# A change to a kernel

A Trainium2 kernel in raw Bass. Each change is traced through the code before it is run; then its result is given, and at the end why.

## The inputs

From the reference program:

~~~python
D_MODEL = 1024
BATCH = 1
SEQ = 512
DEPTH = 2
DEC_BATCH = 8
DEC_SEQ = 16
PAST_LEN = 512
CHUNK = 64
N_EVEN = (DEPTH + 1) // 2
N_ODD = DEPTH // 2
HEAD_DIM = 64
MIX_WIDTH = D_MODEL
FOX_WIDTH = MIX_WIDTH // 2
FOX_HEADS = FOX_WIDTH // HEAD_DIM
RW_WIDTH = MIX_WIDTH - FOX_WIDTH
RW_HEADS = RW_WIDTH // HEAD_DIM
W_LORA = 64
A_LORA = 64
G_LORA = 128
FOX_COLS = 3 * FOX_WIDTH + FOX_HEADS
RW_OFF_W = 3 * RW_WIDTH
RW_OFF_A = RW_OFF_W + W_LORA
RW_OFF_G = RW_OFF_A + A_LORA
RW_COLS = RW_OFF_G + G_LORA
EVEN_IN = FOX_COLS + RW_COLS
Q_BLOCK = 128
GM_CHUNK = 128
GM_GROUPS = 8
GM_WIDTH = D_MODEL
GM_GDIM = GM_WIDTH // GM_GROUPS
D_FF = 2816
FFN_RES_SCALE = 0.5
RMS_EPS = 1e-6
LN_EPS = 1e-5
GN_EPS = 64e-5
kernel_name = 'fox_rwkv7_gmlp_streaming_step'
~~~

The reference program's inputs, by name, type and shape:

~~~text
x_prompt: float32 [1, 512, 1024]
x_sample: float32 [8, 16, 1024]
cache_fox_k: float32 [1, 8, 512, 8, 64]
cache_fox_v: float32 [1, 8, 512, 8, 64]
cache_fox_logf: float32 [1, 8, 512, 8]
state_rwkv: float32 [1, 8, 8, 64, 64]
state_rwkv_shift: float32 [1, 8, 1, 1792]
norm_g: float32 [2, 6, 1024]
ffn_w_in: float32 [2, 2, 1024, 5632]
ffn_w_out: float32 [2, 2, 2816, 1024]
even_w_in: float32 [1, 1024, 3336]
fox_bf: float32 [1, 8]
rw_mu: float32 [1, 1792]
rw_w0: float32 [1, 512]
rw_w2: float32 [1, 64, 512]
rw_a0: float32 [1, 512]
rw_a2: float32 [1, 64, 512]
rw_g2: float32 [1, 128, 512]
rw_kk: float32 [1, 512]
rw_ka: float32 [1, 512]
rw_rk: float32 [1, 8, 64]
rw_ln_g: float32 [1, 512]
rw_ln_b: float32 [1, 512]
even_w_out: float32 [1, 1024, 1024]
gm_w_in: float32 [1, 1024, 2048]
gm_ln_g: float32 [1, 1024]
gm_ln_b: float32 [1, 1024]
gm_w_s: float32 [1, 8, 128, 128]
gm_b_s: float32 [1, 8, 128]
gm_w_out: float32 [1, 1024, 1024]
~~~

## The kernel

This version passes the check below. Parts that the changes do not touch are left out, as marked.

~~~python
import math
from contextlib import ExitStack
import concourse.bass as bass
from concourse import mybir
F32 = mybir.dt.float32
F32R = mybir.dt.float32r
ALU = mybir.AluOpType
ACT = mybir.ActivationFunctionType
AX = mybir.AxisListType.X
P = 128
D = 1024
KD = D // P
SEQ = 512
NSEQ, NEW = 8, 16
TT = SEQ // P + NSEQ * NEW // P
TOK = TT * P
HALF = TOK // 2
D_FF = 2816
FF_CHUNKS = 2
FF_K = D_FF // P // FF_CHUNKS
OUT_N = D // 512
# ... lines 22 to 27 left out
EVEN_BANKS = (4, 5, 6, 7, 0)
ODD_BANKS = (1, 2, 3, 4, 5)
# ... lines 30 to 32 left out
RING = TAIL = 7
FFN = (FF_CHUNKS * FF_K, FF_CHUNKS * OUT_N * FF_K, FF_CHUNKS * OUT_N)
STAGES = {"ffn0": FFN, "even_in": (11, KD, 1), "even_out": (0, OUT_N * KD, OUT_N), "ffn1": FFN, "ffn2": FFN,
          "gm_in": (KD // 2, OUT_N * KD, OUT_N), "gm_out": (0, OUT_N * KD, OUT_N), "ffn3": FFN, "end": (0, 0, 0)}
# ... lines 37 to 108 left out
def before(stage, what):
    total = 0
    for name, counts in STAGES.items():
        if name == stage:
            return total
        total += counts[what]
    raise KeyError(stage)
def build(nc, io):
    ctx = ExitStack()
    with ctx:
        def sb(name, shape, dt=F32):
            return ctx.enter_context(nc.sbuf_tensor(name, shape, dt))
        def sem(name):
            return ctx.enter_context(nc.semaphore(name))
# ... lines 123 to 141 left out
        row_hi = [sb(f"row_hi{i}", [P, 512], F32R) for i in range(2)]
        row_lo = [sb(f"row_lo{i}", [P, 512], F32R) for i in range(2)]
# ... lines 144 to 157 left out
        with ExitStack() as ffn:
            hid_hi = ffn.enter_context(nc.sbuf_tensor("hid_hi", [P, FF_K, TOK], F32R))
            hid_lo = ffn.enter_context(nc.sbuf_tensor("hid_lo", [P, FF_K, TOK], F32R))
            silu = ffn.enter_context(nc.sbuf_tensor("silu", [P, 2, HALF], F32))
            hid = ffn.enter_context(nc.sbuf_tensor("hid", [P, 2, HALF], F32))
            with ExitStack() as in_ring:
                def rb(name, shape, dt=F32R):
                    return in_ring.enter_context(nc.sbuf_tensor(name, shape, dt))
# ... lines 166 to 168 left out
            for i in range(2, RING):
                row_hi.append(ffn.enter_context(nc.sbuf_tensor(f"row_hi{i}", [P, 512], F32R)))
                row_lo.append(ffn.enter_context(nc.sbuf_tensor(f"row_lo{i}", [P, 512], F32R)))
            fifth = ffn.enter_context(nc.sbuf_tensor("fifth", [P, HALF], F32))
        with ExitStack() as even:
            def eb(name, shape, dt=F32):
                return even.enter_context(nc.sbuf_tensor(name, shape, dt))
# ... lines 176 to 179 left out
            with ExitStack() as fox:
                def fb(name, shape, dt=F32):
                    return fox.enter_context(nc.sbuf_tensor(name, shape, dt))
# ... lines 183 to 199 left out
            with ExitStack() as wkv:
                def wb(name, shape, dt=F32):
                    return wkv.enter_context(nc.sbuf_tensor(name, shape, dt))
# ... lines 203 to 215 left out
        with ExitStack() as odd:
            def ob(name, shape):
                return odd.enter_context(nc.sbuf_tensor(name, shape, F32))
# ... lines 219 to 266 left out
        ps = ctx.enter_context(nc.psum_tensor("ps", [P, 8, 512], F32))
# ... lines 268 to 271 left out
        s_pair_lo = [sem("gate_lo"), sem("up_lo")]
# ... lines 273 to 277 left out
        s_row_hi = sem("row_hi_written")
        s_row_lo = sem("row_lo_written")
        s_row_mm = sem("row_products")
        s_out = sem("outputs_summed")
        s_evict = sem("outputs_read")
# ... lines 283 to 327 left out
        s_sum, s_sum_hi, s_sum_lo = (sem(n) for n in ("weight_sums", "weight_sums_hi", "weight_sums_lo"))
        s_prod, s_moved, s_joined = (sem(n) for n in ("sum_products", "products_moved", "products_joined"))
        s_low_k, s_tsum, s_thi, s_tlo = (sem(n) for n in (
# ... lines 331 to 335 left out
        def halves(buf, k):
            if isinstance(k, int):
                return buf[:, k, :].rearrange("p (a b) -> p a b", a=2)
            return buf[:, bass.ds(k, 1), :].rearrange("p o (a b) -> p (o a) b", a=2)
        def sp_pair(sp, n, src_of):
            for c in range(2):
                sp.wait_ge(s_pair_lo[c], n + 1)
                sp.dma_start(pair_raw[c][:, :, :], src_of(c)).then_inc(s_pair_raw[c], 16)
        def sp_row(sp, i, base, half_base, src):
            if early(i, base) is not None:
                return
            last = i - 2 if early(i - 2, base) is None else i - 6
            sp.wait_ge(s_row_lo, base + last + 3)
            sp.dma_start(row_raw[i % 2][:, :], src).then_inc(s_row_raw[i % 2], 16)
# ... lines 350 to 355 stand in the diff
            if rows[0] > 2:
                sp.wait_ge(s_row_lo, base + rows[0] - 7 + 3 + 3)
            for i in rows:
                sp.dma_start(early(i, base), src_of(i)).then_inc(s_early, 16)
# ... lines 360 to 363 left out
        def dve_split_pair(dve, c, n):
            dve.wait_ge(s_pair_hi[c], n + 1)
            dve.tensor_tensor(pair_lo[c][:, :, :], pair_raw[c][:, :, :], pair_hi[c][:, :, :].bitcast(F32),
# ... lines 367 to 372 stand in the diff
            if raw is None:
                raw = row_raw[i % 2][:, :]
                act.wait_ge(s_row_raw[i % 2], (half_base + i // 2 + 1) * 16)
                if early(i + 2, base) is not None:
                    act.sem_inc(s_row_raw[i % 2], 32)
            elif base in ffn_early:
# ... lines 379 to 394 stand in the diff
                pe.wait_ge(s_pair_lo[c], n + 2)
                pe.wait_ge(s_pair_read[c], n + 1)
                for k in range(KD):
                    for w, a in ((pair_hi, act_hi), (pair_hi, act_lo), (pair_lo, act_hi)):
                        for h in range(2):
                            mm = pe.matmul(ps[:, 2 * c + h, 0:HALF], w[c][:, k, :],
                                           a[:, k, h * HALF:(h + 1) * HALF],
                                           start=(k == 0 and w is pair_hi and a is act_hi),
                                           stop=(k == KD - 1 and w is pair_lo))
                mm.then_inc(s_pair_mm[c], 1)
# ... lines 405 to 409 left out
        def pe_first_pair(pe, n, m=None):
            for h in range(2):
                at = HALF if m is None else P * tiles_first(m)
                cols = slice(at, TOK) if h else slice(0, at)
                if m is not None:
                    pe.wait_ge(s_alo, 5 * m + (TT if h else tiles_first(m)))
                for c in range(2):
                    if h == 0:
                        pe.wait_ge(s_pair_lo[c], n + 2)
                        pe.wait_ge(s_pair_read[c], n + 1)
                    for k in range(KD):
                        if m is not None and h == 0:
                            t = (TURN_AT if m else FIRST_TURN_AT).get((c, k))
                            if t is not None:
                                pe_turn(pe, m, t)
                        for w, a in ((pair_hi, act_hi), (pair_hi, act_lo), (pair_lo, act_hi)):
                            mm = pe.matmul(ps[:, 2 * c + h, 0:cols.stop - cols.start], w[c][:, k, :], a[:, k, cols],
                                           start=(k == 0 and w is pair_hi and a is act_hi),
                                           stop=(k == KD - 1 and w is pair_lo))
                    if h:
                        mm.then_inc(s_pair_mm[c], 1)
        def split_ahead(eng, split, n):
            for c in range(2):
# ... lines 433 to 441 stand in the diff
                mm.then_inc(s_row_mm, 1)
            elif k == kt - 1:
                mm.then_inc(s_out, 1)
        def pe_rows(pe, kt, groups, base, group_base, left_hi, left_lo, left_ready, m=None, first=0, pairs_read=None):
            def products(g, k, t):
                row_products(pe, kt, base, left_hi, left_lo, g, k, t)
            for g in range(first // kt, groups):
                by_row = kt - TAIL if m is not None and g == groups - 1 else kt
                for k in range(first % kt if g == first // kt else 0, by_row):
                    pe.wait_ge(s_row_lo, base + g * kt + k + 3)
                    if g == 0:
                        left_ready(k)
                    for t in range(TT):
                        if k == 0 and g % 2 == 0 and t == 0:
                            pe.wait_ge(s_evict, (group_base + g) * TT + 1)
# ... lines 457 to 459 left out
                        if k == 0 and g % 2 == 1 and t == 3:
                            pe.wait_ge(s_evict, (group_base + g - 1) * TT + 3)
                        products(g, k, t)
                if by_row < kt:
                    for t in range(TT):
                        for k in range(by_row, kt):
                            if t == 0:
                                pe.wait_ge(s_row_lo, base + g * kt + k + 3)
                            if t >= 2 and k == by_row + 4 and m < NORMS:
                                if t == 2:
                                    pe.wait_ge(s_evict, (group_base + g) * TT + 1)
                                pe_turn(pe, m, t - 2)
                            products(g, k, t)
        def wait_output(eng, g, t, kt, base, group_base):
            if t < TT - 1:
                eng.wait_ge(s_out, (group_base + g) * (TT - 1) + t + 1)
            else:
                eng.wait_ge(s_row_mm, base + (g + 1) * kt)
# ... lines 478 to 486 left out
        def ffn_counts(stage, c):
            return (before(stage, 0) + c * FF_K, before(stage, 1) + c * (OUT_N * FF_K),
                    before(stage, 1) // 2 + c * (OUT_N * FF_K // 2), before(stage, 2) + c * OUT_N)
        LOAD_AHEAD, SPLIT_AHEAD = 8, 4
        def first_pair_of(stage, c=0):
            n = before(stage, 0) + c * FF_K
            if stage == "even_in":
                src = lambda half: ew_in[:, :, half * P:(half + 1) * P]
            elif stage == "gm_in":
                src = lambda half: gm_in.rearrange("(k p) n -> p k n", p=P)[:, :, half * P:(half + 1) * P]
            else:
                f = int(stage[-1])
# ... lines 499 to 505 stand in the diff
        x_inputs = [io["x_prompt"][0, t * P:(t + 1) * P, :] for t in range(TT - 1)]
        x_inputs.append(io["x_sample"].rearrange("s t d -> (s t) d"))
# ... lines 508 to 513 stand in the diff
            return yflat.rearrange("p (k t a c) -> p k t a c", k=KD, a=2, c=P // 2)[:, 4 * j:4 * j + 4]
        def by_token(buf, j):
            if isinstance(j, int):
                return buf[:, j, :].rearrange("p (t a c) -> p a t c", a=2, c=P // 2)
# ... lines 518 to 522 left out
        def after_first(eng, signal, q, each, n):
            if not isinstance(q, int):
                eng.wait_ge(signal, q * each + (n - each))
            elif q:
                eng.wait_ge(signal, (q - 1) * each + n)
        def sp_ffn(sp, f, load_next):
            w_in = io["ffn_w_in"][f // 2, f % 2].rearrange("(k p) n -> p k n", p=P)
            w_out = io["ffn_w_out"][f // 2, f % 2]
            m = FFN_NORM[f]
# ... lines 532 to 561 stand in the diff
                        for half in range(2):
                            sp.wait_ge(s_pair_mm[half], n0 + FF_K + 1)
                        if f:
                            sp.wait_ge(s_x_stored, 16 * TT * f)
                    if c + 1 == FF_CHUNKS and i in (5, 7, 9, 11, 13):
                        t = (i - 5) // 2
                        sp.dma_start(x[:, t, :], x_memory[t] if f else x_inputs[t]).then_inc(s_x_again, 16)
                    if c + 1 == FF_CHUNKS and i == 16:
                        sp_norm_gains(sp, m + 1)
                    if c + 1 == FF_CHUNKS and i == 4:
                        sp.wait_ge(s_tr, 5 * m + TT)
                        for e, raw in ffn_early[r0].items():
                            k = e % FF_K
                            sp.dma_start(raw, w_out[(c * FF_K + k) * P:(c * FF_K + k + 1) * P, 512:1024])\
# ... lines 576 to 582 stand in the diff
                for k in range(KD // 2):
                    for w, a in ((0, 0), (0, 1), (1, 0)):
                        mm = pe.matmul(ps[:, bank, 0:HALF], weights[w][k], tokens[a][k],
                                       start=(fresh and k == 0 and (w, a) == (0, 0)),
# ... lines 587 to 592 left out
            def half(j, a):
                return [[token_half(buf, 4 * j + k, a) for k in range(4)] for buf in (act_hi, act_lo)]
            pe.wait_ge(s_pair_lo[0], n + 2)
            pe.wait_ge(s_pair_read[0], n + 1)
            product(A_BANK, of_pair(0, 0), half(0, 0), True).then_inc(s_prod, 1)
            pe.wait_ge(s_sum_lo, q * 2 + 1)
# ... lines 599 to 602 left out
            product(A_BANK, of_pair(0, 1), half(1, 0), False).then_inc(s_pair_mm[0], 1)
            pe.wait_ge(s_pair_lo[1], n + 2)
            pe.wait_ge(s_moved, q * 4 + 3)
            product(B_BANK, of_pair(1, 0), of_sum(third), False).then_inc(s_prod, 1)
            pe.wait_ge(s_sum_lo, q * 2 + 2)
            pe.wait_ge(s_moved, q * 4 + 2)
            product(E_BANK, of_sum((s4_hi, s4_lo)), half(1, 1), False).then_inc(s_prod, 1)
            pe.wait_ge(s_joined, q * 3 + 1)
            product(B_BANK, of_pair(1, 1), of_sum(fourth), False).then_inc(s_pair_mm[1], 1)
        def pe_ffn(pe, f, m, m_next):
# ... lines 613 to 624 stand in the diff
                def hidden_ready(k):
                    pe.wait_ge(s_hid_lo, hid_base(f, c) + k + 2)
                pe.wait_ge(s_joined, 3 * (k0 + FF_K - p - 1) + 2)
                pe_rows(pe, FF_K, OUT_N, r0, g0, hid_hi, hid_lo, hidden_ready, m_next if c else None,
                        pairs_read=n0 + FF_K + 1)
        flat_silu, flat_hid = (a[:, :, :].rearrange("p a b -> p (a b)") for a in (silu, hid))
        def hid_base(f, c):
            return (f * FF_CHUNKS + c) * FF_K
# ... lines 633 to 638 left out
        def act_hi0(act, slot, n, raw):
            act.wait_ge(s_wide_raw[slot][0], raw)
            act.wait_ge(s_pair_mm[0], n + 1)
            act.activation(pair_hi[0][:, :, :], raw_slot[slot][0][:, :, :], ACT.Copy).then_inc(s_pair_hi[0], 1)
        def act_hi2(act, slot, n, q):
            act.wait_ge(s_sum, q * 4 + 3)
            act.wait_ge(s_pair_mm[1], n + 1)
            act.activation(pair_hi[1][:, :, :], raw_slot[slot][1][:, :, :], ACT.Copy).then_inc(s_pair_hi[1], 1)
        def act_hi12(act, q):
            act.wait_ge(s_sum, q * 4 + 2)
            after_first(act, s_prod, q, 5, 3)
            act.activation(s12_hi[:, :, :, :], sums[:, :, :, :], ACT.Copy).then_inc(s_sum_hi, 1)
        def act_hi4(act, q):
            act.wait_ge(s_sum, q * 4 + 4)
            after_first(act, s_prod, q, 5, 5)
            act.activation(s4_hi[:, :, :], sums[:, 1, :, :], ACT.Copy).then_inc(s_sum_hi, 1)
        def act_ffn(act, f, m):
            before_m = FFN_NORM[f]
            for c in range(FF_CHUNKS):
                n0, r0, h0, g0 = ffn_counts(f"ffn{f}", c)
                p, k0, hb = SUMMED_FROM[c], summed_base(f, c), hid_base(f, c)
                def tile(j, m=None):
                    summed = j + 1 == p
# ... lines 662 to 668 stand in the diff
                    act.wait_ge(s_pair_mm[0], n0 + j + 2)
                    act.wait_ge(s_pair_read[1], n0 + j + 1)
                    if m is None:
# ... lines 672 to 677 left out
                    act.activation(halves(hid_hi, j), hid[:, :, :], ACT.Copy).then_inc(s_hid_hi, 1)
                    if summed:
                        act_hi2(act, 0, n0 + p, k0)
# ... lines 681 to 686 stand in the diff
                    act.wait_ge(s_prod, q * 5 + 2)
                    after_first(act, s_joined, q, 3, 1)
                    act.activation(fifth[:, :], ps[:, E_BANK, 0:HALF], ACT.Copy).then_inc(s_moved, 1)
                    act.wait_ge(s_prod, q * 5 + 3)
                    after_first(act, s_joined, q, 3, 3)
                    act.activation(silu[:, 1, :], ps[:, B_BANK, 0:HALF], ACT.Copy).then_inc(s_moved, 1)
                    if not last:
                        act_hi12(act, q + 1)
                        act_hi0(act, slot, n + 1, raw)
                    act.wait_ge(s_pair_mm[0], n + 2)
                    act.activation(silu[:, 0, :], ps[:, A_BANK, 0:HALF], ACT.Silu).then_inc(s_pair_read[0], 1)
                    if not last:
                        act_hi4(act, q + 1)
                    act.wait_ge(s_joined, q * 3 + 2)
                    act.activation(silu[:, 1, :], silu[:, 1, :], ACT.Silu).then_inc(s_moved, 1)
                    if not last:
                        act_hi2(act, slot, n + 1, q + 1)
                    act.wait_ge(s_pair_read[1], n + 2)
                    act.wait_ge(s_joined, q * 3 + 3)
                    act.activation(by_token(hid_hi, j), by_half(hid), ACT.Copy).then_inc(s_hid_hi, 1)
# ... lines 707 to 719 stand in the diff
                act_split_row(act, 1, r0, h0)
                summed_tile(FF_K - 1, n0 + FF_K - 1, k0 + FF_K - 1 - p, None, True)
                for i in range(2, OUT_N * FF_K):
# ... lines 723 to 730 stand in the diff
            dve.tensor_tensor(sums[:, 0, :, :], up[:, 0:4, :], up[:, 4:8, :], ALU.add).then_inc(s_sum, 1)
            dve.wait_ge(s_wide_raw[slot][0], raw)
            dve.wait_ge(s_sum, q * 4 + 1)
            dve.tensor_tensor(sums[:, 1, :, :], sums[:, 0, :, :], gate[:, 0:4, :], ALU.subtract).then_inc(s_sum, 1)
            dve.tensor_tensor(up[:, 0:4, :], gate[:, 0:4, :], up[:, 0:4, :], ALU.subtract).then_inc(s_sum, 1)
        def dve_sum4(dve, slot, q):
            dve.wait_ge(s_sum_lo, q * 2 + 1)
            dve.tensor_tensor(sums[:, 1, :, :], raw_slot[slot][0][:, 4:8, :], sums[:, 1, :, :], ALU.subtract)\
               .then_inc(s_sum, 1)
        def dve_lo12(dve, q):
            dve.wait_ge(s_sum_hi, q * 2 + 1)
            dve.tensor_tensor(s12_lo[:, :, :, :], sums[:, :, :, :], s12_hi[:, :, :, :].bitcast(F32), ALU.subtract)\
               .then_inc(s_sum_lo, 1)
        def dve_lo4(dve, q):
            dve.wait_ge(s_sum_hi, q * 2 + 2)
            dve.tensor_tensor(s4_lo[:, :, :], sums[:, 1, :, :], s4_hi[:, :, :].bitcast(F32), ALU.subtract)\
               .then_inc(s_sum_lo, 1)
        def dve_lo_pair(dve, slot, half, n):
            dve.wait_ge(s_pair_hi[half], n + 1)
            dve.tensor_tensor(pair_lo[half][:, :, :], raw_slot[slot][half][:, :, :],
                              pair_hi[half][:, :, :].bitcast(F32), ALU.subtract).then_inc(s_pair_lo[half], 1)
        def dve_high_tokens(dve, f):
            raw = yflat.rearrange("p (k c) -> p k c", k=KD)
            dve.wait_ge(s_alo, 5 * FFN_NORM[f] + TT)
            for k in (0, 4):
                dve.tensor_tensor(raw[:, k:k + 4, :], act_hi[:, k:k + 4, :].bitcast(F32),
# ... lines 757 to 768 left out
        def dve_token_low(dve, f, i):
# ... lines 770 to 772 left out
            dve.tensor_tensor(tiles_of(dst[1]), token_rows(j)[:, :, :, a, :], tiles_of(dst[0]).bitcast(F32),
                              ALU.subtract).then_inc(s_tlo, 1)
        def dve_ffn(dve, f):
            for c in range(FF_CHUNKS):
                n0, r0, h0, g0 = ffn_counts(f"ffn{f}", c)
                hb = hid_base(f, c)
                p, k0 = SUMMED_FROM[c], summed_base(f, c)
# ... lines 780 to 786 stand in the diff
                        dve_lo4(dve, k0)
                    else:
                        dve_split_pair(dve, 0, n0 + j + 1)
# ... lines 790 to 806 left out
                    if summed:
                        dve_lo_pair(dve, 0, 1, n0 + p)
# ... lines 809 to 812 left out
                def summed_tile(j, n, q, slot, last, raw=None):
                    if not last:
                        dve_sums(dve, slot, q + 1, raw)
                        dve_lo12(dve, q + 1)
                        dve_lo_pair(dve, slot, 0, n + 1)
                    dve.wait_ge(s_prod, q * 5 + 4)
                    dve.wait_ge(s_moved, q * 4 + 2)
                    dve.wait_ge(s_hid_lo, j + (hb + 1))
                    dve.tensor_tensor(hid[:, 1, :], fifth[:, :], ps[:, B_BANK, 0:HALF], ALU.add).then_inc(s_joined, 1)
                    if not last:
                        dve_sum4(dve, slot, q + 1)
                    dve.wait_ge(s_prod, q * 5 + 5)
                    dve.wait_ge(s_moved, q * 4 + 3)
                    dve.tensor_tensor(silu[:, 1, :], silu[:, 1, :], ps[:, E_BANK, 0:HALF], ALU.add).then_inc(s_joined, 1)
                    if not last:
                        dve_lo4(dve, q + 1)
                    dve.wait_ge(s_pair_mm[1], n + 2)
                    dve.wait_ge(s_pair_read[0], n + 2)
                    dve.tensor_tensor(hid[:, 0, :], silu[:, 0, :], ps[:, B_BANK, 0:HALF], ALU.mult)\
                       .then_inc(s_pair_read[1], 1)
                    dve.wait_ge(s_moved, q * 4 + 4)
                    dve.wait_ge(s_joined, q * 3 + 1)
                    dve.tensor_tensor(hid[:, 1, :], silu[:, 1, :], hid[:, 1, :], ALU.mult).then_inc(s_joined, 1)
                    if not last:
                        dve_lo_pair(dve, slot, 1, n + 1)
                    dve.wait_ge(s_hid_hi, j + (hb + 1))
                    dve.tensor_tensor(by_token(hid_lo, j), by_half(hid), by_token(hid_hi, j).bitcast(F32),
                                      ALU.subtract).then_inc(s_hid_lo, 1)
                if c == 0:
                    dve_high_tokens(dve, f)
# ... lines 843 to 863 stand in the diff
                    dst = y[:, t, g * 512:(g + 1) * 512]
                    if c == 0:
                        dve.tensor_copy(dst, ps[:, bank, :]).then_inc(s_evict, 1)
                    else:
                        dve.wait_ge(s_evict, g0 * TT + 1)
                        dve.tensor_tensor(dst, dst, ps[:, bank, :], ALU.add).then_inc(s_evict, 1)
                splits_and_outputs(FF_K, OUT_N, split, evict, last=(c == 0))
            return lambda t: evict(OUT_N - 1, t)
        NORMS = 6
        def act_norm_halves(act, m, groups, tiles=range(TT)):
            first = 10 * (m - 1)
            for t in tiles:
                if t == 0:
                    act.activation(warm[:, :], eps[:, 0:1], ACT.Sqrt)
                act.wait_ge(s_evict, (groups - 2) * TT + t + 2)
# ... lines 879 to 915 left out
        def act_norm(act, m, scale, groups):
            first = 10 * (m - 1)
            for s in range(TT):
                n = first + TT + s
                act.wait_ge(s_evict, groups * TT - TT + s + 2)
# ... lines 921 to 1028 left out
        def sp_even_in(sp):
# ... lines 1030 to 1043 left out
            with sp.Fori(1, NQK) as j:
                sp_pair(sp, n0 + j, lambda c: ew_in[:, :, bass.ds(j * 256 + c * P, P)])
            with sp.Fori(0, 4) as j:
                sp_pair(sp, n0 + NQK + j, lambda c: ew_in[:, :, bass.ds(j * 256 + c * P + FOXC, P)])
            sp.wait_ge(s_c8, 1)
            sp.dma_start(c8_memory.rearrange("o (h c) -> (o h) c", h=FOXH), c8).then_inc(s_c8_stored, 16)
            with sp.Fori(4, NRW) as j:
                sp_pair(sp, n0 + NQK + j, lambda c: ew_in[:, :, bass.ds(j * 256 + c * P + FOXC, P)])
# ... lines 1052 to 1060 left out
        def pe_even_in(pe):
            n0, r0, g0 = (before("even_in", i) for i in range(3))
            pe_first_pair(pe, n0, 1)
# ... lines 1064 to 1075 left out
            with pe.Fori(1, NQK) as j:
                pe_pair(pe, n0 + j)
# ... lines 1078 to 1082 left out
            with pe.Fori(NQK, NQK + 2) as j:
                pe_pair(pe, n0 + j)
# ... lines 1085 to 1098 left out
            pe_pair(pe, n0 + NQK + 2)
            turn_keys(2)
            turn_keys(3)
            pe_pair(pe, n0 + NQK + 3)
            turn_keys(4)
            with pe.Fori(NQK + 4, NQK + NRW) as j:
                pe_pair(pe, n0 + j)
# ... lines 1106 to 1109 left out
            def beside_rows(k):
# ... lines 1111 to 1113 left out
                elif k == 1:
                    pe.wait_ge(s_last, 2 * NRW)
                    turn_last(range(12))
                elif k == 4:
                    pe.wait_ge(s_kt_read, TT + 1)
                    turn_last(range(12, 2 * NRW))
            pe_rows(pe, KD, 1, r0, g0, act_hi, act_lo, beside_rows, pairs_read=n0 + NQK + NRW + 1)
        def act_even_in(act):
# ... lines 1122 to 1154 left out
            for j in range(NRW):
                n = n0 + NQK + j
                for c in range(2):
# ... lines 1158 to 1168 left out
                    elif c == 0:
# ... lines 1170 to 1173 left out
            g0 = before("even_in", 2)
            for t in (1, 3):
                wait_output(act, 0, t, KD, r0, g0)
                act.activation(vtok[:, t, :], ps[:, EVEN_BANKS[t], :], ACT.Copy).then_inc(s_evict, 1)
        def dve_even_in(dve):
            n0, r0, g0 = (before("even_in", i) for i in range(3))
# ... lines 1180 to 1182 left out
            def tile(n, dst, last, scale=None):
# ... lines 1184 to 1190 left out
                elif scale is None:
# ... lines 1192 to 1222 left out
            for j in range(NRW):
# ... lines 1224 to 1229 left out
                elif j == 3:
                    keys(2)
                    keys(3)
                elif j == 4:
                    keys(4)
                for c in range(2):
# ... lines 1236 to 1245 left out
                    elif c == 0:
                        dve_split_row(dve, 0, r0)
                        dve_split_row(dve, 1, r0)
            for k in range(2, KD):
# ... lines 1250 to 1254 left out
                elif k == 6:
                    dve.wait_ge(s_kt, TT + 2)
                    dve.tensor_copy(last_rows[:, 12 * P:14 * P], ps[0:9, 1, 0:2 * P]).then_inc(s_kt_read, 1)
            for t in (0, 2, 4):
                wait_output(dve, 0, t, KD, r0, g0)
                dve.tensor_copy(vtok[:, t, :], ps[:, EVEN_BANKS[t], :]).then_inc(s_evict, 1)
        def sp_even_outputs(sp):
            sp.wait_ge(s_evict, (before("even_in", 2) + 1) * TT + 1)
# ... lines 1263 to 1375 left out
        def pe_prompt(pe):
# ... lines 1377 to 1408 left out
            pe.wait_ge(s_evict, (before("even_in", 2) + 1) * TT + 1)
# ... lines 1410 to 1418 left out
        def sp_streams(sp):
# ... lines 1420 to 1425 left out
            for b in range(NSEQ):
                slot = b % 2
# ... lines 1428 to 1433 left out
                sp.dma_start(k_cache[slot], io["cache_fox_k"][0, b].rearrange("(t p) h d -> p t (h d)", p=P))\
                  .then_inc(s_kc[slot], 16)
# ... lines 1436 to 1439 left out
                sp.dma_start(v_cache[slot], io["cache_fox_v"][0, b].rearrange("(t p) h d -> p t (h d)", p=P))\
                  .then_inc(s_vc[slot], 16)
# ... lines 1442 to 1624 left out
        def pool_fox_setup(pool):
# ... lines 1626 to 1629 left out
            pool.affine_select(out=sel, in_=sel, compare_op=ALU.not_equal, fill=1.0, base=0,
                               pattern=[[-FOXH, NSEQ], [-1, FOXH], [0, NEW]], channel_multiplier=1).then_inc(s_sel, 1)
            pool.wait_ge(s_sel, 1)
            pool.affine_select(out=sel, in_=sel, compare_op=ALU.not_equal, fill=1.0, base=-NSEQ * FOXH,
# ... lines 1634 to 1673 left out
        def stepper(signal, steps, body):
            names = iter([n for n in steps[body if isinstance(body, str) else "prompt"]
                          if n[-1] != "-" or isinstance(body, str) or body >= n.count("-")])
# ... lines 1677 to 1694 left out
        def sp_rwkv(sp):
# ... lines 1696 to 1712 left out
            first_pair_of("ffn1")(sp)
# ... lines 1714 to 1887 left out
        def pe_grams_and_turns(pe, X, step):
            def turn(src, bank):
                for p in range(4):
                    mm = pe.transpose(ps[:, bank, p * P:(p + 1) * P], src[:, p, :], ident[:, :])
# ... lines 1892 to 1920 left out
        def pe_y1(pe, X, step, lv):
# ... lines 1922 to 1928 left out
            for bank in range(2):
                for hh in range(4 * bank, 4 * bank + 4):
                    for c in range(2):
                        mm = pe.matmul(ps[part(c), bank, part(hh % 4)], lt[part(c), part(hh)], t_inv[part(c), part(hh)],
                                       start=True, stop=True)
                step(mm, f"y1{'ab'[bank]}{lv}")
# ... lines 1935 to 1964 left out
        def pe_var(pe, X, step, bank):
            pe.wait_ge(s_rwa, A["y_sq", X])
            step(pe.matmul(ps[:, bank, :], two_heads, centred(X)[1], start=True, stop=True), "var-")
# ... lines 1968 to 1981 left out
        def pe_chunk(pe, X, step, c):
# ... lines 1983 to 1994 left out
            elif X:
# ... lines 1996 to 2056 left out
        def pe_rwkv_streams(pe):
# ... lines 2058 to 2110 left out
            pe.wait_ge(s_evict, before("even_out", 2) * TT + 1)
# ... lines 2112 to 2158 left out
        def act_tokens(act, X, step):
            act.wait_ge(s_rwe, E["q_turn", X])
            step(act.activation(t_inv, ps[:, 2, :], ACT.Copy), "t_first")
            for bank, name, dst in ((4, "b", b_tok), (5, "k", k_tok), (6, "v", v_tok), (7, "a", a_tok)):
                act.wait_ge(s_rwe, E[f"turn_{name}", X])
                step(act.activation(dst, ps[:, bank, :], ACT.Copy), f"{name}_tok")
# ... lines 2165 to 2187 left out
        def act_y_log(act, X, step, bank, tail):
            act.wait_ge(s_rwe, E["var", X])
            step(act.activation(centred(X)[1], ps[:, bank, :], ACT.Ln, bias=eps[:, 2:3], scale=1 / HEAD), "y_log" + tail)
# ... lines 2191 to 2234 left out
        def act_rwkv_streams(act):
# ... lines 2236 to 2278 left out
            act_norm_halves(act, 2, before("even_out", 2) + OUT_N)
# ... lines 2280 to 2308 left out
        def dve_yc(dve, X, step, bank, name):
# ... lines 2310 to 2313 left out
            step(dve.scalar_tensor_tensor(out=centred(X)[0], in0=ps[:, bank, :], scalar=-1 / HEAD, in1=y_t,
# ... lines 2315 to 2334 left out
        def dve_state(dve, X, step, c):
# ... lines 2336 to 2339 left out
            elif X:
# ... lines 2341 to 2383 left out
        def dve_rwkv_streams(dve):
# ... lines 2385 to 2396 left out
            r0, g0 = before("even_out", 1), before("even_out", 2)
# ... lines 2398 to 2425 left out
            def evict(g, t):
                wait_output(dve, g, t, KD, r0, g0)
                bank = (ODD_BANKS if g % 2 else EVEN_BANKS)[t]
                dve.tensor_copy(y[:, t, g * 512:(g + 1) * 512], ps[:, bank, :]).then_inc(s_evict, 1)
# ... lines 2430 to 2486 left out
        def sp_mixer_out(sp, stage, w, load_next, first=0, last=OUT_N * KD, ahead=LOAD_AHEAD):
            r0 = before(stage, 1)
            for i in range(first, last):
                n, k = i // KD, i % KD
                if i == OUT_N * KD - ahead:
                    load_next(sp)
                sp_row(sp, i, r0, r0 // 2, w[k * P:(k + 1) * P, n * 512:(n + 1) * 512])
        def pe_mixer_out(pe, stage, m, first=0):
            pe_rows(pe, KD, OUT_N, before(stage, 1), before(stage, 2), act_hi, act_lo, lambda k: None, m, first)
        def act_mixer_out(act, stage, m, first=0):
            r0 = before(stage, 1)
            for i in range(first, OUT_N * KD):
                act_split_row(act, i, r0, r0 // 2)
                if i >= KD + 3:
                    act_norm_halves(act, m, before(stage, 2) + OUT_N, (i - KD - 3,))
                if i == OUT_N * KD - SPLIT_AHEAD:
                    split_ahead(act, act_split_pair, before(stage, 0))
        def dve_mixer_out(dve, stage, first=0):
            r0, g0 = before(stage, 1), before(stage, 2)
            def evict(g, t):
                wait_output(dve, g, t, KD, r0, g0)
                bank = (ODD_BANKS if g % 2 else EVEN_BANKS)[t]
                dve.tensor_copy(y[:, t, g * 512:(g + 1) * 512], ps[:, bank, :]).then_inc(s_evict, 1)
            def split(i):
                dve_split_row(dve, i, r0)
                if i == OUT_N * KD - SPLIT_AHEAD:
                    split_ahead(dve, dve_split_pair, before(stage, 0))
            splits_and_outputs(KD, OUT_N, split, evict, last=False, first=first)
# ... lines 2515 to 2530 left out
        def sp_gmlp(sp):
            n0, r0, g0 = (before("gm_in", i) for i in range(3))
            w = gm_in.rearrange("(k p) n -> p k n", p=P)
            sp.wait_ge(s_evict, g0 * TT + 1)
# ... lines 2535 to 2574 left out
        def pe_gmlp(pe):
            n0, r0, g0 = (before("gm_in", i) for i in range(3))
# ... lines 2577 to 2623 left out
            for k in range(KD):
                pe.wait_ge(s_row_lo, r0 + k + 3)
                for t in range(TT):
                    if k == 0 and t == 0:
                        pe.wait_ge(s_evict, g0 * TT + 1)
# ... lines 2629 to 2635 left out
            for t in range(TT):
                if t == 3:
                    pe.wait_ge(s_evict, g0 * TT + 3)
# ... lines 2639 to 2654 left out
            pe.wait_ge(s_evict, g1 * TT + 1)
# ... lines 2656 to 2668 left out
        def act_gmlp(act):
            n0, r0, g0 = (before("gm_in", i) for i in range(3))
# ... lines 2671 to 2690 left out
            def evict(g, t):
                wait_output(act, g, t, KD, r0, g0)
                act.activation(y[:, t, g * 512:(g + 1) * 512], ps[:, (ODD_BANKS if g % 2 else EVEN_BANKS)[t], :],
                               ACT.Gelu, accum_out=ln_stat[:, g, t:t + 1]).then_inc(s_evict, 1)
# ... lines 2695 to 2745 left out
        def dve_gmlp(dve):
            n0, r0, g0 = (before("gm_in", i) for i in range(3))
# ... lines 2748 to 2779 left out
            for i, bank in enumerate((1, 2)):
                dve.tensor_tensor(u_bias[:, 4 * i:4 * i + 4, SEQ:TOK], u_cols[:, 4 * i:4 * i + 4, SEQ:TOK],
                                  ps[:, bank, :].rearrange("p (g t) -> p g t", g=4), ALU.mult).then_inc(s_ub, 1)
# ... lines 2783 to 2791 left out
            def mean(t):
                dve.wait_ge(s_evict, (g0 + 1) * TT + t + 2)
# ... lines 2794 to 2885 left out
        def _(pool):
# ... lines 2887 to 2893 left out
            pool.affine_select(out=ident[:, :], in_=ident[:, :], compare_op=ALU.not_equal, fill=1.0,
                               base=0, pattern=[[-1, P]], channel_multiplier=1).then_inc(s_const, 1)
# ... lines 2896 to 2936 left out
        def _(dve):
            dve.sem_inc(s_pair_lo[0], 1)
            dve.sem_inc(s_pair_lo[1], 1)
# ... lines 2940 to 2942 left out
            dve.sem_inc(s_evict, 1)
# ... lines 2944 to 3034 left out
~~~

## The check

Each version is built for the chip and then run in the instruction-level simulator with its race detector on. The run must end, and the outputs must be finite and agree with the reference within bounds. A version can fail by a data race, a semaphore race, a deadlock, NaN or inf, wrong values, a read of memory that it has not written, or a refusal by the build. The simulator fills memory that was never written with NaN and refuses most reads of bytes that still belong to an earlier tile. The race detector takes semaphore waits and drains, with what follows from them, as order. Queue order serves between TensorE's matmuls and transposes, except in the row-tile case below; on another engine it does not order a compute instruction's write after an earlier compute instruction's read, whatever the distance. It also counts as data races, when nothing orders them, two engines on one PSUM bank and 32-partition quadrant, reads included; two matmuls from different row tiles of one tiling mode into one bank and quadrant; and two Pool instructions in which different Q7 cores both read or both write the same 16 partitions, the cores being counted from each operand's start partition. A wait on an engine's compute instruction covers its earlier compute instructions. Most reads of SBUF or PSUM bytes last written under another tensor's name are refused, padding included.

## Change 1, to the kernel above

~~~diff
--- before.py
+++ after.py
@@ -350,6 +350,7 @@
         early_rows = {}
         ffn_early = {before(f"ffn{f}", 1) + OUT_N * FF_K: {OUT_N * FF_K - TAIL + i: xn_buf[:, 512 * i:512 * i + 512]
                                                            for i in range(4)} for f in range(4)}
+        first_chunks = [before(f"ffn{f}", 1) for f in range(4)]
         def early(i, base):
             return early_rows.get(base, ffn_early.get(base, {})).get(i)
         def sp_early_rows(sp, base, rows, src_of):
@@ -367,6 +368,10 @@
                               ALU.subtract).then_inc(s_pair_lo[c], 1)
         def ring(base):
             return 2 if base == before("even_in", 1) else RING
+        def row_slot(i, base):
+            if base in first_chunks and i >= 2 * RING:
+                return (0, 1, 5, 6)[(i - 2 * RING) % 4]
+            return i % ring(base)
         def act_split_row(act, i, base, half_base):
             n = ring(base)
             raw = early(i, base)
@@ -379,16 +384,18 @@
                 act.wait_ge(s_ffn_early, 16 * 4 * (list(ffn_early).index(base) + 1))
             elif i in (2, 9):
                 act.wait_ge(s_early, 16 * (8 * list(early_rows).index(base) + (4 if i == 2 else 8)))
-            if base + i >= n:
+            if base in first_chunks and i >= 2 * RING + 2:
+                act.wait_ge(s_row_mm, base + i - 3)
+            elif base + i >= n:
                 act.wait_ge(s_row_mm, base + max(0, i - n + 1))
-            act.activation(row_hi[i % n][:, :], raw, ACT.Copy).then_inc(s_row_hi, 1)
+            act.activation(row_hi[row_slot(i, base)][:, :], raw, ACT.Copy).then_inc(s_row_hi, 1)
         def dve_split_row(dve, i, base):
-            n = ring(base)
+            n = row_slot(i, base)
             dve.wait_ge(s_row_hi, base + i + 1)
             raw = early(i, base)
             if raw is None:
                 raw = row_raw[i % 2][:, :]
-            dve.tensor_tensor(row_lo[i % n][:, :], raw, row_hi[i % n][:, :].bitcast(F32),
+            dve.tensor_tensor(row_lo[n][:, :], raw, row_hi[n][:, :].bitcast(F32),
                               ALU.subtract).then_inc(s_row_lo, 1)
         def pe_pair(pe, n):
             for c in range(2):
@@ -433,9 +440,9 @@
                 split(eng, c, n)
         def row_products(pe, kt, base, left_hi, left_lo, g, k, t):
             i, bank = g * kt + k, (ODD_BANKS if g % 2 else EVEN_BANKS)[t]
-            n = ring(base)
+            n = row_slot(i, base)
             for w, a in ((row_hi, left_hi), (row_hi, left_lo), (row_lo, left_hi)):
-                mm = pe.matmul(ps[:, bank, :], a[:, k, t * P:(t + 1) * P], w[i % n][:, :],
+                mm = pe.matmul(ps[:, bank, :], a[:, k, t * P:(t + 1) * P], w[n][:, :],
                                start=(k == 0 and w is row_hi and a is left_hi),
                                stop=(k == kt - 1 and w is row_lo))
             if t == TT - 1:
@@ -499,7 +506,7 @@
                 w_in = io["ffn_w_in"][f // 2, f % 2].rearrange("(k p) n -> p k n", p=P)
                 src = lambda half: w_in[:, :, c * FF_K * P + half * D_FF:c * FF_K * P + half * D_FF + P]
             return lambda sp: sp_pair(sp, n, src)
-        SUMMED_FROM = (3, 1)
+        SUMMED_FROM = (3, 0)
         SUMMED = sum(FF_K - first_j for first_j in SUMMED_FROM)
         A_BANK, B_BANK, E_BANK = 0, 2, 7
         FFN_NORM = (0, 2, 3, 5)
@@ -508,6 +515,11 @@
         raw_slot = [ring_raw, pair_raw]
         def summed_base(f, c):
             return f * SUMMED + (FF_K - SUMMED_FROM[0]) * c
+        def raw_of(f, c, m):
+            slot, first_chunk = (m + c) % 2, FF_K - SUMMED_FROM[0]
+            other = FF_K - SUMMED_FROM[1]
+            in_first, in_second = (first_chunk + 1 - slot) // 2, (other + slot) // 2
+            return slot, 16 * (f * (in_first + in_second) + c * in_first + m // 2 + 1)
         def token_half(buf, k, a):
             return buf[:, k, :].rearrange("p (t a c) -> p a t c", a=2, c=P // 2)[:, a, :, :]
         def token_rows(j):
@@ -532,30 +544,31 @@
             for c in range(FF_CHUNKS):
                 n0, r0, h0, _ = ffn_counts(f"ffn{f}", c)
                 p, k0 = SUMMED_FROM[c], summed_base(f, c)
-                def columns_at(j, half):
+                def columns_at(c, j, half):
                     n = (c * FF_K + j) * P + half * D_FF
                     return w_in[:, :, n:n + P]
-                def summed_pair(slot, j):
+                def summed_pair(c, slot, j):
                     for half in range(2):
-                        sp.dma_start(raw_slot[slot][half][:, :, :], columns_at(j, half))\
+                        sp.dma_start(raw_slot[slot][half][:, :, :], columns_at(c, j, half))\
                           .then_inc(s_wide_raw[slot][half], 16)
                 for j in range(1, p):
-                    sp_pair(sp, n0 + j, lambda half: columns_at(j, half))
+                    sp_pair(sp, n0 + j, lambda half: columns_at(c, j, half))
                     if j == 1 and f:
                         for t in range(TT):
                             sp.wait_ge(s_xnew, 5 * (m - 1) + t + 1)
                             sp.dma_start(x_memory[t], x[:, t, :]).then_inc(s_x_stored, 16)
                 if r0:
                     sp.wait_ge(s_row_mm, r0)
-                summed_pair(0, p)
-                for half in range(2):
-                    sp.wait_ge(s_pair_lo[half], n0 + p + 1)
-                summed_pair(1, p + 1)
+                if c == 0:
+                    summed_pair(c, 0, p)
+                    for half in range(2):
+                        sp.wait_ge(s_pair_lo[half], n0 + p + 1)
+                summed_pair(c, (1 + c) % 2, p + 1)
                 for j in range(p + 2, FF_K):
                     sp.wait_ge(s_sum_lo, 2 * (k0 + j - p - 1))
                     for half in range(2):
                         sp.wait_ge(s_pair_lo[half], n0 + j)
-                    summed_pair((j - p) % 2, j)
+                    summed_pair(c, (j - p + c) % 2, j)
                 for i in range(OUT_N * FF_K):
                     n, k = i // FF_K, i % FF_K
                     if c + 1 == FF_CHUNKS and i == 2:
@@ -576,7 +589,13 @@
                               .then_inc(s_ffn_early, 16)
                         k = i % FF_K
                     if i == OUT_N * FF_K - LOAD_AHEAD:
-                        (first_pair_of(f"ffn{f}", c + 1) if c + 1 < FF_CHUNKS else load_next)(sp)
+                        if c + 1 < FF_CHUNKS:
+                            sp.wait_ge(s_sum_lo, 2 * (k0 + FF_K - p))
+                            for half in range(2):
+                                sp.wait_ge(s_pair_lo[half], n0 + FF_K + 1)
+                            summed_pair(c + 1, 1, 0)
+                        else:
+                            load_next(sp)
                     sp_row(sp, i, r0, h0, w_out[(c * FF_K + k) * P:(c * FF_K + k + 1) * P, n * 512:(n + 1) * 512])
         def pe_summed(pe, n, q):
             def product(bank, weights, tokens, fresh):
@@ -613,12 +632,11 @@
             for c in range(FF_CHUNKS):
                 n0, r0, _, g0 = ffn_counts(f"ffn{f}", c)
                 p, k0 = SUMMED_FROM[c], summed_base(f, c)
-                if c:
-                    pe.wait_ge(s_evict, g0 * TT - 1)
-                pe_first_pair(pe, n0, None if c else m)
-                for j in range(1, p):
-                    pe_pair(pe, n0 + j)
-                pe.wait_ge(s_tlo, 4 * (f + 1))
+                if c == 0:
+                    pe_first_pair(pe, n0, m)
+                    for j in range(1, p):
+                        pe_pair(pe, n0 + j)
+                    pe.wait_ge(s_tlo, 4 * (f + 1))
                 pe_summed(pe, n0 + p, k0)
                 with pe.Fori(0, FF_K - p - 1) as i:
                     pe_summed(pe, i + (n0 + p + 1), i + (k0 + 1))
@@ -662,7 +680,7 @@
                     act.activation(warm[:, :], eps[:, 0:1], ACT.Silu)
                     if summed:
                         act_hi12(act, k0)
-                        act_hi0(act, 0, n0 + p, k0 // 2 * 16 + 16)
+                        act_hi0(act, 0, n0 + p, raw_of(f, 0, 0)[1])
                         act_hi4(act, k0)
                     else:
                         act_split_pair(act, 0, n0 + j + 1)
@@ -681,6 +699,8 @@
                     else:
                         act_split_pair(act, 1, n0 + j + 1)
                 def summed_tile(j, n, q, slot, last, raw=None):
+                    if c and isinstance(j, int) and j == 0:
+                        act.wait_ge(s_evict, g0 * TT - 3)
                     act.wait_ge(s_prod, q * 5 + 1)
                     act.wait_ge(s_pair_read[1], n + 1)
                     act.activation(ps[:, B_BANK, 0:HALF], ps[:, A_BANK, 0:HALF], ACT.Copy).then_inc(s_moved, 1)
@@ -707,13 +727,18 @@
                 if c == 0:
                     tile(0, before_m)
                     act_token_sums(act, f)
-                for j in range(1 - c, p):
+                for j in range(1, p):
                     tile(j)
-                summed_tile(p, n0 + p, k0, 1, False, k0 // 2 * 16 + 16)
+                slot, raw = raw_of(f, c, 1)
+                summed_tile(p, n0 + p, k0, slot, False, raw)
                 with act.Fori(0, (FF_K - p) // 2 - 1) as i:
                     for u in range(2):
-                        summed_tile(i * 2 + (p + 1 + u), i * 2 + (n0 + p + 1 + u), i * 2 + (k0 + 1 + u), u, False,
-                                    i * 16 + (k0 // 2 * 16 + 32))
+                        slot, raw = raw_of(f, c, 2 + u)
+                        summed_tile(i * 2 + (p + 1 + u), i * 2 + (n0 + p + 1 + u), i * 2 + (k0 + 1 + u), slot, False,
+                                    i * 16 + raw)
+                if (FF_K - p) % 2:
+                    slot, raw = raw_of(f, c, FF_K - p - 1)
+                    summed_tile(FF_K - 2, n0 + FF_K - 2, k0 + FF_K - p - 2, slot, False, raw)
                 for half in range(2):
                     act.sem_inc(s_pair_raw[half], 16 * (FF_K - p))
                 act_split_row(act, 0, r0, h0)
@@ -723,8 +748,14 @@
                     act_split_row(act, i, r0, h0)
                     if c == 1 and i == FF_K + 3:
                         act_norm_halves(act, m, g0 + OUT_N)
-                    if i == OUT_N * FF_K - SPLIT_AHEAD and (f < 3 or c == 0):
+                    if i == OUT_N * FF_K - SPLIT_AHEAD and c and f < 3:
                         split_ahead(act, act_split_pair, n0 + FF_K)
+                if c == 0:
+                    q1, (slot, raw) = k0 + FF_K - p, raw_of(f, 1, 0)
+                    act_hi12(act, q1)
+                    act_hi0(act, slot, n0 + FF_K, raw)
+                    act_hi4(act, q1)
+                    act_hi2(act, slot, n0 + FF_K, q1)
         def dve_sums(dve, slot, q, raw):
             gate, up = raw_slot[slot]
             dve.wait_ge(s_wide_raw[slot][1], raw)
@@ -780,7 +811,7 @@
                 def tile(j, m=None):
                     summed = j + 1 == p
                     if summed:
-                        dve_sums(dve, 0, k0, k0 // 2 * 16 + 16)
+                        dve_sums(dve, 0, k0, raw_of(f, 0, 0)[1])
                         dve_lo12(dve, k0)
                         dve_lo_pair(dve, 0, 0, n0 + p)
                         dve_sum4(dve, 0, k0)
@@ -843,21 +874,34 @@
                     tile(0, FFN_NORM[f])
                     dve_token_sums(dve, f)
                     dve_token_low(dve, f, 0)
-                for j in range(1 - c, p):
+                for j in range(1, p):
                     tile(j)
-                summed_tile(p, n0 + p, k0, 1, False, k0 // 2 * 16 + 16)
+                slot, raw = raw_of(f, c, 1)
+                summed_tile(p, n0 + p, k0, slot, False, raw)
                 with dve.Fori(0, (FF_K - p) // 2 - 1) as i:
                     for u in range(2):
-                        summed_tile(i * 2 + (p + 1 + u), i * 2 + (n0 + p + 1 + u), i * 2 + (k0 + 1 + u), u, False,
-                                    i * 16 + (k0 // 2 * 16 + 32))
+                        slot, raw = raw_of(f, c, 2 + u)
+                        summed_tile(i * 2 + (p + 1 + u), i * 2 + (n0 + p + 1 + u), i * 2 + (k0 + 1 + u), slot, False,
+                                    i * 16 + raw)
+                if (FF_K - p) % 2:
+                    slot, raw = raw_of(f, c, FF_K - p - 1)
+                    summed_tile(FF_K - 2, n0 + FF_K - 2, k0 + FF_K - p - 2, slot, False, raw)
                 dve_split_row(dve, 0, r0)
                 dve_split_row(dve, 1, r0)
                 summed_tile(FF_K - 1, n0 + FF_K - 1, k0 + FF_K - 1 - p, None, True)
                 def split(i):
                     if i > 1:
                         dve_split_row(dve, i, r0)
-                    if i == OUT_N * FF_K - SPLIT_AHEAD and (f < 3 or c == 0):
+                    if i == OUT_N * FF_K - SPLIT_AHEAD and c and f < 3:
                         split_ahead(dve, dve_split_pair, n0 + FF_K)
+                    if c == 0 and i == OUT_N * FF_K - 1:
+                        q1, (slot, raw) = k0 + FF_K - p, raw_of(f, 1, 0)
+                        dve_sums(dve, slot, q1, raw)
+                        dve_lo12(dve, q1)
+                        dve_lo_pair(dve, slot, 0, n0 + FF_K)
+                        dve_sum4(dve, slot, q1)
+                        dve_lo4(dve, q1)
+                        dve_lo_pair(dve, slot, 1, n0 + FF_K)
                 def evict(g, t):
                     wait_output(dve, g, t, FF_K, r0, g0)
                     bank = (ODD_BANKS if g % 2 else EVEN_BANKS)[t]
~~~

### Trace

1. The hunks in order.
 - `first_chunks` lists the row base of chunk 0 of each FFN.
 - `row_slot` sends rows 14 and up of those chunks to ring slots 0, 1, 5, 6. `act_split_row` waits `i - 3` on `s_row_mm` for rows 16 and up. `dve_split_row` and `row_products` use the new slot.
 - `SUMMED_FROM` becomes (3, 0), so the second chunk is all summed tiles. `raw_of` gives slot and `s_wide_raw` value.
 - `sp_ffn`: chunk 1's pair 0 is loaded into `pair_raw` at row 14 of chunk 0.
 - `pe_ffn`: chunk 1 drops `pe.wait_ge(s_evict, g0 * TT - 1)` and `pe_first_pair`.
 - `act_ffn`: `summed_tile` gains `act.wait_ge(s_evict, g0 * TT - 3)` when c = 1, j = 0. An odd tail tile and a split at the end of chunk 0 are added.
 - `dve_ffn`: the same tail tile, and the splits for chunk 1's pair 0 inside `split(21)`.

2. Ring slots. Do the new slots overwrite a row still being multiplied? Rows 7 to 13 sit in slots 0 to 6. Row 14 goes to slot 0 (row 7) and waits `base + 8`; row 15 to slot 1 (row 8) waits `base + 9`. Row 16 goes to slot 5, held by row 12, and waits `base + 13`. Row 17 goes to slot 6 (row 13) and waits `base + 14`. Row 18 returns to slot 0 (row 14) and waits `base + 15`. Row 21 waits `base + 18`. Each wait covers its old tenant, and the low half follows through `s_row_hi`.

3. Reuse of the `in_ring` bytes at the end of chunk 0. The sums start after `dve_split_row(21)`, whose `s_row_hi` wait inherits ACT's `s_row_mm >= base + 18`. Rows up to 17 are multiplied by then, so slots 2 to 4, last used by rows 9 to 11, are free. Which bytes overlay which is in left-out lines (166 to 168).

4. Counts of `raw_of`. Chunk 0 has 8 summed tiles: four per slot, and `in_first` gives (9 - 0)//2 = 4 and (9 - 1)//2 = 4. Chunk 1 has 11, starting in slot 1: even m gives 6 in slot 1, odd m gives 5 in slot 0. `in_second` gives (11 + 1)//2 = 6 and 11//2 = 5. SP loads j = 0 into slot 1, j = 1 into (1 + 1)%2 = 0, j = 2 into (2 - 0 + 1)%2 = 1. They agree.

5. Loop trips. p = 3: tile 3, then 3 trips of two (4 to 9), then 10; 8 % 2 = 0, no tail. p = 0: tile 0, 4 trips of two (1 to 8), tail tile 9, then 10. PE runs 1 + 10. For the tail, the next tile is m = 10, and `raw_of(f, c, 10)` names it, slot 1. `s_pair_raw` gets 3 loads plus 8 in chunk 0 and 11 in chunk 1, again 22 per FFN.

6. Deadlock at the hand-over? DVE in `split(21)`: `dve_sums` needs the load SP issues at i = 14, whose waits (`s_sum_lo >= 2 * (k0 + 8)`, `s_pair_lo >= n0 + 12`) are met by chunk 0's tiles. `dve_lo12` needs `act_hi12`, which needs sums 1 and 2. `dve_lo_pair(0)` needs `act_hi0`. `dve_sum4` needs `s_sum_lo`; `dve_lo4` needs `act_hi4`; the last low half needs `act_hi2`. ACT issues 12, 0, 4, 2 in that order, after its own row 21. No cycle appears.

7. PSUM banks after the removed PE wait. Chunk 0's second group leaves its outputs in `ODD_BANKS = (1, 2, 3, 4, 5)`, tile t in the t-th. Chunk 1's first summed tile uses `A_BANK, B_BANK, E_BANK = 0, 2, 7`. Banks 0 and 7 belong to the even group, t = 4 and t = 3; their evictions are of group 0. The order of those evictions against `split(21)` is in the unprinted `splits_and_outputs`. If they come earlier on DVE, PE's `s_pair_lo[0] >= n0 + 2` covers them. Bank 2 is tile t = 1 of the odd group.

8. Who still reads bank 2? `evict(1, 1)` does `dve.tensor_copy(dst, ps[:, bank, :])` with bank = 2. It needs row 21's products for t = 1, so it comes on DVE after row 21's split, and by the code's layout after the sums and low halves that `split(21)` now adds. The increments that let PE start chunk 1 therefore precede this eviction.

9. Who first writes bank 2? ACT, in `summed_tile(0)`: `act.activation(ps[:, B_BANK, 0:HALF], ps[:, A_BANK, 0:HALF], ACT.Copy)`. Its waits are `s_evict >= g0 * TT - 3`, `s_prod >= q * 5 + 1` and `s_pair_read[1] >= n0 + 1`.

10. What does `g0 * TT - 3` mean? `dve.sem_inc(s_evict, 1)` starts the count at 1, so after tile t of group G the value is G * 5 + t + 2. `act_norm_halves` uses just that: `(groups - 2) * TT + t + 2`. For G = g0 - 1, t = 0 gives 5 g0 - 3, t = 1 gives 5 g0 - 2, t = 2 gives 5 g0 - 1. The removed PE wait, 5 g0 - 1, matched bank 3, the highest that `pe_first_pair` writes. For ffn0, g0 = 2: the new wait is 7, reached by `evict(1, 0)` on bank 1; bank 2 is free only at 8.

11. Does another wait close the gap? `s_prod` comes from PE's product into bank 0, gated on `s_pair_lo[0]` and on `s_pair_read[0]`, all incremented before `evict(1, 1)`. `s_pair_read[1] >= n0 + 1` is met by chunk 0's last tile. ACT's preceding end-of-chunk splits wait on `s_sum` and `s_pair_mm`, also older. DVE's own later waits cannot order an earlier read on it against ACT. Nothing puts DVE's read of bank 2 before ACT's write, and both touch all four quadrants. The Trainium skill's PSUM page states that two engines on one bank and quadrant at once collide.

12. The remaining places: the odd tail and the hidden writes of chunk 1 (after PE's `s_pair_mm`, which follows the row products in PE order) show no fault. The forecast is a data race, met in the first FFN's chunk hand-over: the ACT copy into bank 2 against the DVE eviction of odd tile 1, one count short on `s_evict`. It rests only on printed counts and would be flagged whatever the timing, since no order exists.

Verdict before the run: it fails with a data race (chance of passing: 8 in 100).

### Result

The version failed with a data race.

~~~text
PsumBankConflict: PSUM bank conflict (core 0): Activation WRITE(ps) and the earlier DVE READ(ps) both use PSUM bank 2, partitions 0-31, and nothing orders them: the earlier instruction is DVE instruction #179 and engine Activation is only synchronized with DVE instructions through #178.
Prior Instruction I-6007 : DVE TensorCopy wait:S[outputs_summed]>=6 out=[dt.float32@y_set+1536:[[5120, 128], [1, 512]]] in=[dt.float32@ps_set+1024:[[4096, 128], [1, 512]]]  update:S[outputs_read]++1
Current Instruction I-1814 : ACT Activation wait:S[up_read]>=12 out=[dt.float32@ps_set+1024:[[4096, 128], [1, 320]]] in=[dt.float32@ps_set:[[4096, 128], [1, 320]], 0, 1, 0] func=ActivationFunctionType.Copy  update:S[products_moved]++1
~~~

## Trying a fix

Steps 8 to 11 found it: DVE #179, on `outputs_summed` >= 6, is `evict(1, 1)` reading bank 2; ACT's Activation is the bank 0 to bank 2 copy in `summed_tile(0)`, synchronized only through #178. Its added wait must count tile 1, so `g0 * TT - 2`, placed before that write.

~~~diff
--- before.py
+++ after.py
@@ -701,5 +701,5 @@
                 def summed_tile(j, n, q, slot, last, raw=None):
                     if c and isinstance(j, int) and j == 0:
-                        act.wait_ge(s_evict, g0 * TT - 3)
+                        act.wait_ge(s_evict, g0 * TT - 2)
                     act.wait_ge(s_prod, q * 5 + 1)
                     act.wait_ge(s_pair_read[1], n + 1)
~~~

For ffn0 the wait becomes 8, the value that `evict(1, 1)` itself produces, so DVE's read of bank 2 precedes ACT's write; PE's later product there follows `s_moved`. No cycle shows: ACT's four end-of-chunk splits, which `split(21)` needs, stand before the wait. The remaining risk is a fault hidden behind this one, most likely in the unprinted byte overlay that the early sums reuse or in the group 0 evictions of banks 0 and 7. Chance of passing: 84 in 100.

The patched version passed the check.

The run confirms that with `g0 * TT - 2` the race on bank 2 is gone and no other fault shows in the simulator; the patched version was not run on a chip. The patch cures the fault: it orders ACT's first copy after `evict(1, 1)`. It gives up the overlap of that copy with this one eviction and keeps the rest of the change. The printed lines show no other place to mend.

## Why change 1 failed

The deciding rule comes from the check, and from the PSUM page of the Trainium skill: two engines on one bank and quadrant must be ordered. Before the change, `pe.wait_ge(s_evict, g0 * TT - 1)` stood ahead of `pe_first_pair` and protected the bank. The skill page reports a hardware error and wrong data for overlap. By the code, an early ACT copy would also overwrite output not yet evicted. Harm on a chip follows where the timing allows; not run.

The trace in hindsight. The forecast was right. Step 10 decided it, with steps 8, 9 and 11 supplying the reader, the writer and the lack of another order; the message bears them out. Steps 3 and 7 left points on unprinted lines, the byte overlay of the ring and the order inside `splits_and_outputs`. The patched version, which differs from the failing one only in the wait's count, passed, so neither point shows a fault in the simulator, nor do the slot, load and deadlock checks of steps 2 to 6.

To carry over. When a change replaces an eviction wait by a smaller one on another engine, convert the count, with its starting increment, into the tiles and PSUM banks it releases, and compare them with every bank written behind the wait that no other order protects. Here the first bank written is bank 0, but the wait has to protect bank 2.
